# A change to a kernel

A Trainium2 kernel in raw Bass. Each change is traced through the code before it is run; then its result is given, and at the end why.

## The inputs

From the reference program:

~~~python
D_MODEL = 1024
BATCH = 1
SEQ = 256
DEPTH = 2
DEC_BATCH = 8
DEC_SEQ = 1
PAST_LEN = 1024
PAGE_SIZE = 128
N_A_LAYERS = DEPTH // 2
N_B_LAYERS = DEPTH - N_A_LAYERS
D_PLE = 256
D_FF = 2816
EPS = 1e-6
SSM_EXPAND = 2
D_INNER = SSM_EXPAND * D_MODEL
SSM_HEAD_DIM = 64
SSM_HEADS = D_INNER // SSM_HEAD_DIM
SSM_GROUPS = 8
HEADS_PER_GROUP = SSM_HEADS // SSM_GROUPS
D_STATE = 128
CONV_W = 4
CONV_DIM = D_INNER + 2 * SSM_GROUPS * D_STATE
SSD_CHUNK = 128
ATT_HEAD_DIM = 64
ATT_HEADS = D_MODEL // ATT_HEAD_DIM
ATT_KV_HEADS = 4
ATT_GROUP = ATT_HEADS // ATT_KV_HEADS
WINDOW = 128
Q_BLOCK = 128
ROPE_THETA = 10000.0
kernel_name = "yoco_mamba2_swa_sink_macaron_decoder_step"
F32 = jnp.float32
~~~

The reference program's inputs, by name, type and shape:

~~~text
x_prompt: float32 [1, 256, 1024]
x_sample: float32 [8, 1, 1024]
state_ssm: float32 [1, 8, 32, 64, 128]
state_conv: float32 [1, 8, 3, 4096]
cache_k: float32 [8, 128, 4, 64]
cache_v: float32 [8, 128, 4, 64]
p_prompt: float32 [2, 1, 256, 256]
p_sample: float32 [2, 8, 1, 256]
ffn1_norm: float32 [2, 1024]
ffn1_wi: float32 [2, 1024, 5632]
ffn1_wo: float32 [2, 2816, 1024]
mix_norm: float32 [2, 1024]
ffn2_norm: float32 [2, 1024]
ffn2_wi: float32 [2, 1024, 5632]
ffn2_wo: float32 [2, 2816, 1024]
ple_norm: float32 [2, 1024]
ple_gate: float32 [2, 1024, 1024]
ple_proj: float32 [2, 256, 1024]
ssm_in: float32 [1, 1024, 6176]
ssm_conv_w: float32 [1, 4, 4096]
ssm_conv_b: float32 [1, 4096]
ssm_dt_bias: float32 [1, 32]
ssm_a_log: float32 [1, 32]
ssm_d: float32 [1, 32]
ssm_norm: float32 [1, 2048]
ssm_out: float32 [1, 2048, 1024]
kv_norm: float32 [1024]
w_kv: float32 [1024, 512]
k_norm: float32 [64]
w_q: float32 [1, 1024, 1024]
q_norm: float32 [1, 64]
attn_sinks: float32 [1, 16]
w_o: float32 [1, 1024, 1024]
~~~

## The kernel

This version passes the check below. Parts that the changes do not touch are left out, as marked.

~~~python
from contextlib import ExitStack
import numpy as np
import concourse.bass as bass
from concourse import mybir
F32 = mybir.dt.float32
F32R = mybir.dt.float32r
ACT = mybir.ActivationFunctionType
ALU = mybir.AluOpType
AX = mybir.AxisListType
P = 128
D = 1024
KT = D // P
T = 256
SEQS = 8
N = T + SEQS
FT = 2816 // P
EPS = 1e-6
HEADS = 32
XT = 16
# ... lines 20 to 32 left out
A0, _a = {}, 0
for _name, _n in STAGES:
    A0[_name] = _a
# ... lines 36 to 39 left out
NORM = {"f1i0": 0, "sin": 1, "f2i0": 2, "pg0": 3, "f1i1": 4, "q": 5, "f2i1": 6, "pg1": 7}
POOLED = ["sin", "f2i0", "pg0", "f1i1", "q", "f2i1", "pg1"]
XREADY = {"f1i0": 0, "sin": 8, "f2i0": 16, "pg0": 24, "f1i1": 32, "q": 40, "f2i1": 48, "pg1": 56}
HREADY = {"f1o0": 0, "sout": FT, "f2o0": FT + XT, "f1o1": 2 * FT + XT, "o": 3 * FT + XT, "f2o1": 3 * FT + XT + 8}
C_ID, C_TRI, C_ONE, C_BLK, C_ROT, C_COS, C_SIN, C_MASK = 0, 128, 256, 384, 512, 640, 640 + N, 640 + 2 * N
# ... lines 45 to 49 left out
V_CW, V_CB, V_D, V_NG, V_ALOG, V_DTB, V_KN, V_QN, V_SINKD, V_SINK = 72, 200, 232, 248, 264, 265, 266, 267, 268, 269
NV = 269 + AH
# ... lines 52 to 78 left out
def late_unit(n):
    if n < 17:
        return U0["f2i0"] + 10 + 2 * n
    if n < 40:
        return U0["pp0"] + n - 17
# ... lines 84 to 90 stand in the diff
def trunk_kernel(nc, weights, xT, pT, cst, vec, convst, ssm0, kcT, vc_in, ck, cv,
                 y_out, ssm_p, conv_t, kv_p, ssm_s, conv_h, k_old, v_old, kv_new):
    dtx_rows = nc.dram_tensor("dtx_rows", (G, SEQS * 256), F32, kind="Internal").ap()
    stat_rows = nc.dram_tensor("stat_rows", (G, N), F32, kind="Internal").ap()
    with ExitStack() as ctx:
        def sb(name, shape, dt=F32):
            return ctx.enter_context(nc.sbuf_tensor(name, shape, dt))
        def sem(name):
            return ctx.enter_context(nc.semaphore(name))
# ... lines 100 to 106 left out
        with nc.sbuf_tensor("under", [P, 2 * FT * N], F32) as under:
            h0buf = [under[:, o:o + 2048] for o in (0, 8 * N, 22 * N)]
            xraw = under[:, 16 * N:16 * N + 4 * 268].rearrange("p (k n) -> p k n", k=4)
            cbb = [under[:, 16 * N + 1072 + 256 * b:16 * N + 1328 + 256 * b] for b in range(2)]
            isc = under[:, 40 * N:40 * N + 256]
# ... lines 112 to 117 stand in the diff
        xact = sb("xact", [P, CT, N])
        with nc.sbuf_tensor("xh2", [P, KT, N], F32R) as xh2, nc.sbuf_tensor("xl2", [P, KT, N], F32R) as xl2:
            pass
        zs = sb("zs", [P, XT, N])
# ... lines 122 to 126 left out
        vs = sb("vs", [P, NV])
        avec = sb("avec", [P, 1])
        gsq = sb("gsq", [P, 2, N])
        small = sb("small", [P, 1024])
        bank = [ctx.enter_context(nc.psum_tensor(f"bank{b}", [P, 512], F32)) for b in range(4)]
# ... lines 132 to 135 left out
        ident, tri, ones = cs[:, C_ID:C_ID + P], cs[:, C_TRI:C_TRI + P], cs[:, C_ONE:C_ONE + P]
        eps = cs[:, C_EPS:C_EPS + 1]
        blk, rot = cs[:, C_BLK:C_BLK + P], cs[:, C_ROT:C_ROT + P]
        cosT, sinT, mask = cs[:, C_COS:C_COS + N], cs[:, C_SIN:C_SIN + N], cs[:, C_MASK:C_MASK + 384]
        sq3 = sq[:, :].rearrange("p (k n) -> p k n", k=KT)
# ... lines 141 to 144 left out
        a_free = sem("a_free")
# ... lines 146 to 156 left out
        hl_ready = sem("hl_ready")
# ... lines 158 to 165 left out
        dve_step = sem("dve_step")
        pool_step = sem("pool_step")
# ... lines 168 to 224 left out
        head_sq = sem("head_sq")
# ... lines 226 to 235 left out
        m_ready = sem("m_ready")
        r_ready = sem("r_ready")
        q_cos = sem("q_cos")
        q_sin = sem("q_sin")
        roped = sem("roped")
# ... lines 241 to 245 left out
        dec_p = sem("dec_p")
        dec_d = sem("dec_d")
        dec_a = sem("dec_a")
        dec_a_go = sem("dec_a_go")
        s_done = sem("s_done")
        s_max = sem("s_max")
        s_exp = sem("s_exp")
        s_prob = sem("s_prob")
# ... lines 254 to 262 stand in the diff
        block = ctx.enter_context(nc.Block())
        dd = small[0:64, 0:N]
        o_ = N
        dtT = [small[:, o_ + 32 * c:o_ + 32 * c + 32] for c in range(2)]
        o_ += 64
        da4 = [small[:, o_ + P * c:o_ + P * c + P] for c in range(2)]
# ... lines 269 to 302 left out
        pj = [[xact[:, j, :] for j in range(8)], [zs[:, j, :] for j in range(8)]]
        qf, kf, vf = xact[:, 0:8, :], xact[:, 8:10, :], xact[:, 10:12, :]
        xf = xact[:, :, :].rearrange("p k n -> p (k n)")
        vtok = xf[:, 12 * N:12 * N + 512].rearrange("p (c n) -> p c n", c=2)
        kc = xf[:, 14 * N:14 * N + 2048].rearrange("p (k s w) -> p k s w", k=2, s=SEQS)
# ... lines 308 to 320 stand in the diff
            count[0] += 1
            ins.then_inc(step, 1)
            eng.wait_ge(step, count[0])
        @block.sync
        def _(sp):
            sp.dma_start(raw[:, 0, :], weights[0]).then_inc(raw_landed[0], 16)
            sp.dma_start(vs[:, :], vec).then_inc(w_init, 16)
# ... lines 328 to 345 left out
        def _(pe):
# ... lines 347 to 352 left out
            def unit_a(stage, i, j, b_wait=None, x_wait=False, rh=xh, rl=xl, kv_wait=False, banks=4):
                u, _, s = unit(U0[stage], i, j)
                out = bank[(A0[stage] + j) % banks]
                pe.wait_ge(lo_ready, u + 1)
                pe.wait_ge(a_free, A0[stage] + j + 4 * i + 5 - banks)
                if b_wait is not None:
                    pe.wait_ge(b_free, 8 * b_wait + (A0[stage] + j) % 4 + 1)
# ... lines 360 to 410 left out
            def query_unit(t, tiles=range(KT)):
# ... lines 412 to 415 left out
                else:
                    pe.wait_ge(a_free, A0["q"] + t + 3)
# ... lines 418 to 421 left out
            def key_sums():
# ... lines 423 to 425 left out
                pe.matmul(bank[6][:, 0:N], blk, gu[:, 1, :], start=True, stop=True).then_inc(k_sum, 1)
            def key_turn():
# ... lines 428 to 430 left out
                pe.matmul(bank[7][:, 0:N], rot, kf[:, 1, :], start=True, stop=True).then_inc(k_rot, 1)
                for c in range(2):
                    for n_ in range(2):
                        mm = pe.transpose(bank[5][:, 256 * c + 128 * n_:256 * c + 128 * n_ + 128], vf[:, n_, 128 * c:128 * c + 128], ident)
                mm.then_inc(v_tr, 1)
            def turn(t):
                pe.wait_ge(head_sq, t + 1)
                if t == 0:
                    pe.wait_ge(b_free, 8 * 3 + 3)
# ... lines 440 to 445 stand in the diff
            def scores(t):
                pe.wait_ge(roped, t + 1)
# ... lines 448 to 456 left out
                for b in range(2):
                    pe.matmul(bank[4 + b][:, 128:384], qf[halves[b], t, 128:256], kf[halves[b], t // 4, 0:256], start=False, stop=False)
                for b in range(2):
                    mm = pe.matmul(bank[4 + b][:, 0:128], qf[halves[b], t, 0:128], kf[halves[b], t // 4, 0:128], start=False, stop=True)
                mm.then_inc(s_done, 1)
            def transposes(t):
# ... lines 463 to 468 stand in the diff
                mm.then_inc(p_tr, 1)
            def weighted_sum(t):
                pe.wait_ge(p_read, t + 1)
                if t == 0:
                    pe.wait_ge(a_free, A0["q"] + 3 + 4)
                else:
                    pe.wait_ge(hl_ready, HREADY["o"] + t)
                out = [bank[3][64 * b:64 * b + 64, :] for b in range(2)]
                pt = [probs_t[t % 2][:, b, :] for b in range(2)]
                v_ = [slice(64 * (2 * (t // 4) + b), 64 * (2 * (t // 4) + b) + 64) for b in range(2)]
                for b in range(2):
                    pe.matmul(out[b][:, 0:128], vtok[:, 0, v_[b]], pt[b][:, 0:128], start=True, stop=True)
                for b in range(2):
                    pe.matmul(out[b][:, 128:256], vtok[:, 0, v_[b]], pt[b][:, 128:256], start=True, stop=False)
                for b in range(2):
                    mm = pe.matmul(out[b][:, 128:256], vtok[:, 1, v_[b]], pt[b][:, 256:384], start=False, stop=True)
                mm.then_inc(pv_done, 1)
            def decode_scores(kp):
# ... lines 487 to 523 stand in the diff
            def ffn_in(stage, b_wait, aside=None, **ops):
                first_units(stage, b_wait, **ops)
                if aside:
# ... lines 527 to 530 left out
            def unit_b(stage, u, s, kt, where, order, first, hready):
                pe.wait_ge(lo_ready, u + 1)
                pe.wait_ge(hl_ready, hready)
                rh, rl = (hh[:, kt, :], hl[:, kt, :]) if isinstance(kt, int) else (
                    hh[:, bass.ds(kt, 1), :].rearrange("p a n -> p (a n)"), hl[:, bass.ds(kt, 1), :].rearrange("p a n -> p (a n)"))
                for m in order:
                    if first and stage == "f2o0" and m >= 4:
# ... lines 538 to 549 stand in the diff
                pe.wait_ge(lo_ready, U0["sout"] + j + 1)
                pe.wait_ge(hl_ready, HREADY["sout"] + j + 1)
                for m in tiles:
                    mm = split_products(bank[m][:, 0:N], (U0["sout"] + j) % RING, m, hh[:, j, :], hl[:, j, :], j == 0, False)
                if last:
                    mm.then_inc(unit_used, 1)
            def stage_b(stage, n, after, begun=0):
                h0_ = HREADY[stage]
                if not begun:
                    u, _, s = unit(U0[stage], 0, 0)
# ... lines 560 to 562 left out
                with pe.Fori(0, loops) as i:
                    for j in range(begun, RING + begun):
                        u, _, s = unit(U0[stage], i, j)
                        unit_b(stage, u, s, i * RING + j, after, range(8), False, i * RING + (h0_ + j + 1))
                for j in range(begun + loops * RING, n - 2):
                    u, _, s = unit(U0[stage], 0, j)
                    unit_b(stage, u, s, j, after, range(8), False, h0_ + j + 1)
                pe.wait_ge(lo_ready, U0[stage] + n)
                pe.wait_ge(hl_ready, h0_ + n)
# ... lines 572 to 577 left out
            def embed(stage, layer):
                pe.wait_ge(pl_ready, layer + 1)
                for j in range(2):
                    u, _, s = unit(U0[stage], 0, j)
                    pe.wait_ge(lo_ready, u + 1)
                    for m in range(4):
                        if j == 0:
                            if m == 1:
                                pe.wait_ge(dtx_row, 1)
                            pe.wait_ge(a_free, A0[stage] + 1)
                        else:
                            pe.wait_ge(a_free, A0[stage] + m + 1)
# ... lines 590 to 592 left out
            def embed_piece(n):
                j, m = n // 4, n % 4
                pe.wait_ge(pl_ready, 2)
                pe.wait_ge(lo_ready, U0["pp1"] + j + 1)
# ... lines 597 to 607 stand in the diff
            def chunk_in(k):
                g, c = k // 2, k % 2
                r = slice(128 * c, 128 * c + 128)
# ... lines 611 to 617 left out
                pe.transpose(bank[4][:, 384:512], xact[:, 2 * g + 1, r], ident).then_inc(ssd_in, 1)
# ... lines 619 to 627 left out
                pe.matmul(diff, ident_r, mask_r.unsqueeze(1).to_broadcast([P, 4, P]), start=False, stop=True).then_inc(ssd_diff, 1)
# ... lines 629 to 662 left out
            def decode_columns(g):
# ... lines 664 to 669 left out
                c_ = N + 24 * g
# ... lines 671 to 688 left out
            def sin_unit(j):
                u, _, s = unit(U0["sin"], 0, j)
# ... lines 691 to 750 left out
            pe.wait_ge(a_free, A0["f2i0"] + 4)
# ... lines 752 to 780 left out
            for s_ in range(3, PAIRS):
# ... lines 782 to 786 left out
                if s_ >= 4:
                    weighted_sum(s_ - 4)
            scores(5)
            transposes(4)
            turn(7)
            embed_piece(0)
# ... lines 793 to 817 stand in the diff
            stage_b("f2o1", FT, "pg1")
            first_units_p("pg1", 5)
        @block.scalar
        def _(act):
            steps = [0]
            def round_unit(u, q, s):
                act.wait_ge(raw_landed[s], q * 16 + 16)
                act.wait_ge(unit_used, u + 1)
                act.activation(whi[:, s, :], raw[:, s, :], ACT.Copy).then_inc(hi_ready, 1)
            def ahead(stage, i, j):
                if U0[stage] + RING + j < NU:
                    round_unit(*unit(U0[stage] + RING, i, j))
            def late_outers(u):
                for n in range(8 * SEQS):
                    q, k = n // 8, n % 8
                    if k < 4 and late_unit(n) == u:
                        if k == 0:
                            act.wait_ge(late_b_in[q % 2], 16 * (q // 2 + 1))
                        for i in (2 * k, 2 * k + 1):
                            part = late_b(q)[:, 256 * i:256 * i + 256]
                            act.activation(part, part, ACT.Copy, scale=dact[:, q, 0, i:i + 1]).then_inc(late_outer, 1)
# ... lines 839 to 851 left out
            def high_x(m, gain, xh=xh):
                act.activation(xh[:, m, :], x[:, m, :], ACT.Copy, scale=vs[:, gain + m:gain + m + 1]).then_inc(xh_ready, 1)
            def square_x(m):
                act.activation(sq3[:, m, :], x[:, m, :], ACT.Square).then_inc(sq_ready, 1)
# ... lines 856 to 993 left out
            def gather_steps():
                act.wait_ge(dt_d_step, DT_STEPS)
                for q in range(4):
                    r, c = slice(32 * q, 32 * q + 32), slice(66 * q, 66 * q + 66)
                    act.activation(dd[0:32, c], xact[r, 8, 0:66], ACT.Copy)
                    ins = act.activation(dd[32:64, c], xact[r, 14, 0:66], ACT.Copy)
                ins.then_inc(dt_a_step, 1)
            for s_ in range(SLOTS):
# ... lines 1002 to 1027 left out
                if s_ == PRE_AT + 5:
# ... lines 1029 to 1034 left out
                    for b in range(2):
                        hs = slice(64 * b, 64 * b + 64)
                        spread = lambda ps: ps[hs, 0:256].rearrange("p (s k b) -> p b k s", s=SEQS, b=2)[:, b]
                        act.activation(da_d[hs, :, :], spread(bank[6]), ACT.Exp)
                        ins = act.activation(dt_d[hs, :, :], spread(bank[7]), ACT.Copy)
# ... lines 1040 to 1092 left out
            def embed_copy(n):
                j, m = n // 4, n % 4
                if n == 0:
                    act.wait_ge(a_free, A0["pp1"] + 4)
                if m < 3:
                    act.wait_ge(pj_done, 3 * (2 + j) + m + 1)
                else:
                    act.wait_ge(unit_used, U0["pp1"] + j + 1 + RING)
                act.activation(pj[1][n], bank[EMBED_BANK[n]][:, 0:N], ACT.Copy).then_inc(a_free, 1)
# ... lines 1102 to 1104 left out
            def exps(t):
                p = t % 2
                act.wait_ge(s_max, 2 * t + 1)
                for b in range(2):
                    for c in range(2):
                        n_, cols = 2 * c + b, slice(128 * c, 128 + 256 * c)
# ... lines 1111 to 1114 left out
            def copy_turned(t):
                act.wait_ge(p_tr, t + 1)
                act.activation(probs_t[t % 2][:, :, :], turned[:, :, 0:384], ACT.Copy).then_inc(p_read, 1)
            def high_o(t):
                act.wait_ge(pv_done, t + 1)
                act.activation(hh[:, t, 0:T], bank[3][:, 0:T], ACT.Copy).then_inc(hh_ready, 1)
            def decode_exp():
                act.wait_ge(dec_a_go, 1)
                act.activation(dP, dS, ACT.Exp, bias=dm[:, 1:2], accum_out=dm[:, 2:3])
                act.activation(dm[:, 3:4], dm[:, 1:2], ACT.Exp, bias=vs[:, V_SINKD:V_SINKD + 1]).then_inc(dec_a, 1)
# ... lines 1125 to 1129 left out
            act.activation(vtok, bank[5][:, :].rearrange("p (c n) -> p c n", c=2), ACT.Copy).then_inc(v_tok, 1)
            act.activation(ident_r, ident, ACT.Copy)
            act.activation(mask_all, mask, ACT.Copy).then_inc(mask_ready, 1)
# ... lines 1133 to 1135 left out
            for s_ in range(3, PAIRS):
# ... lines 1137 to 1145 left out
                if s_ >= 4:
                    high_o(s_ - 4)
            ahead("q", 0, 7)
            copy_turned(4)
            exps(5)
# ... lines 1151 to 1173 stand in the diff
            ffn_in("f2i1", "f2o1", 3)
            ahead_all("f2o1", FT)
# ... lines 1176 to 1178 left out
        def _(dve):
            steps = [0]
# ... lines 1181 to 1183 left out
            def ahead(stage, i, j):
                if U0[stage] + RING + j < NU:
                    low_unit(*unit(U0[stage] + RING, i, j))
# ... lines 1187 to 1194 left out
            def low_x(m, gain, n_, xh=xh, xl=xl):
                dve.wait_ge(xh_ready, n_ + m + 1)
                dve.scalar_tensor_tensor(out=xl[:, m, :], in0=x[:, m, :], scalar=vs[:, gain + m:gain + m + 1],
                                         in1=xh[:, m, :].bitcast(F32), op0=ALU.mult, op1=ALU.subtract).then_inc(xl_ready, 1)
            def add_b(stage, n, scale, gain, after):
                b = BSTAGE[stage]
                for m in range(KT):
# ... lines 1202 to 1205 left out
                    dve.scalar_tensor_tensor(out=x[:, m, :], in0=bank[m][:, 0:N], scalar=scale, in1=x[:, m, :],
                                             op0=ALU.mult, op1=ALU.add).then_inc(b_free, 1)
# ... lines 1208 to 1286 left out
            def gates(gate, layer, gain):
                def gated_add(j):
# ... lines 1289 to 1291 left out
                    dve.tensor_tensor(x[:, j, :], x[:, j, :], t_, ALU.add).then_inc(x_final, 1)
# ... lines 1293 to 1317 left out
            def key_rope():
                dve.wait_ge(k_rot, 1)
                dve.tensor_tensor(gu[:, 2, :], bank[6][:, 0:N], sinT, ALU.mult)
                link(dve, dve_step, steps, dve.tensor_tensor(gu[:, 3, :], bank[7][:, 0:N], sinT, ALU.mult))
                dve.wait_ge(k_cos, 2)
                for j in range(2):
                    dve.tensor_tensor(kf[:, j, :], gu[:, j, :], gu[:, 2 + j, :], ALU.add).then_inc(k_roped, 1)
            def rope_sin(t):
                dve.wait_ge(rot_done, t + 1)
                if t == 0:
# ... lines 1328 to 1334 stand in the diff
                dve.wait_ge(q_sin, t + 1)
                dve.tensor_tensor(qf[:, t, :], gu[:, t % 2, :], gu[:, 2 + t % 2, :], ALU.add).then_inc(roped, 1)
            dve.sem_inc(a_free, 4)
# ... lines 1338 to 1349 left out
            t_, e_, m_, r_, q_, s2_, a_ = (xact[:, 8 + k, 0:66] for k in range(7))
# ... lines 1351 to 1353 left out
            def dt_take():
                dve.wait_ge(unit_used, U0["sin"] + 1 + RING)
                for q in range(4):
                    r, c = slice(32 * q, 32 * q + 32), slice(66 * q, 66 * q + 66)
                    ins = dve.tensor_tensor(t_[r], bank[0][r, c], rstd[r, c], ALU.mult)
                ins.then_inc(a_free, 1)
                dve.wait_ge(a_free, A0["sin"] + 1 + 4)
# ... lines 1361 to 1396 left out
            def pre_tokens():
                dve.wait_ge(pre_p, 1)
                for c in range(2):
                    dve.tensor_copy(dtT[c], bank[4][:, 64 * c + 32:64 * c + 64])
                    ins = dve.tensor_copy(da4[c].rearrange("p (k h) -> p k h", k=4), bank[4][:, 64 * c:64 * c + 32].unsqueeze(1).to_broadcast([P, 4, HEADS]))
                ins.then_inc(pre_d, 1)
                for k in (0, 32):
                    ins = dve.tensor_tensor(dgl[k:k + 32], ident[k:k + 32, k:k + 32].unsqueeze(1).to_broadcast([32, SEQS, HEADS]),
                                            dd[k:k + 32, T:N].unsqueeze(2).to_broadcast([32, SEQS, HEADS]), ALU.mult)
                ins.then_inc(pre_d, 1)
            def pre_sums():
# ... lines 1408 to 1413 left out
                for k in (32, 96):
                    ins = dve.tensor_tensor(cum4[k:k + 32], bank[2][k:k + 32, 0:256], cum4[k:k + 32].bitcast(F32), ALU.subtract)
                link(dve, dve_step, steps, ins)
            def pre_diff(c):
# ... lines 1418 to 1421 left out
                ins = dve.tensor_scalar(diffL[c][64:128], cum_[64:128], -1.0, None, ALU.mult)
# ... lines 1423 to 1426 left out
            def decode_read(g):
# ... lines 1428 to 1432 left out
                c_ = N + 24 * g
# ... lines 1434 to 1467 left out
            def finish(g):
                dve.wait_ge(ssd_tr, g + 1)
                for n_ in range(2):
                    xt_ = xact[:, 2 * g + n_, 0:T]
                    ins = dve.scalar_tensor_tensor(out=xt_, in0=xt_, scalar=vs[:, V_D + 2 * g + n_:V_D + 2 * g + n_ + 1],
# ... lines 1473 to 1566 left out
            for j in range(4):
                take((kf if j < 2 else vf)[:, j % 2, :], "kv", j)
                ahead("kv", 0, j)
# ... lines 1570 to 1602 stand in the diff
                link(dve, dve_step, steps, dve.reciprocal(dm[:, 4:5], dm[:, 4:5]))
                link(dve, dve_step, steps, dve.tensor_scalar(dP, dP, dm[:, 4:5], None, ALU.mult))
                dve.tensor_scalar(dgP, ident, dP[:, 128:129], None, ALU.mult).then_inc(dec_d, 1)
            def maxima(t):
                p = t % 2
                dve.wait_ge(s_done, t + 1)
                dve.tensor_reduce(mx[p][:, 0:2], scores_[:, :, 0:128], AX.X, ALU.max)
                link(dve, dve_step, steps, dve.tensor_reduce(mx[p][:, 2:4], scores_[:, :, 128:384], AX.X, ALU.max))
                dve.wait_ge(r_ready, t + 1)
                link(dve, dve_step, steps, dve.scalar_tensor_tensor(out=mx[p], in0=mx[p], scalar=-1.0, in1=r4[:, 4 * t:4 * t + 4], op0=ALU.mult, op1=ALU.mult))
                dve.tensor_tensor(nmx[p], mx[p], nsink[:, 4 * t:4 * t + 4], ALU.min).then_inc(s_max, 1)
                dve.wait_ge(s_max, 2 * t + 1)
                dve.tensor_tensor(esi[p], nmx[p], nsink[:, 4 * t:4 * t + 4], ALU.subtract).then_inc(s_max, 1)
            def probabilities(t):
# ... lines 1617 to 1621 left out
                dve.tensor_tensor(probs[p][:, :, 128:384], probs[p][:, :, 128:384], rr[p][:, 2:4].unsqueeze(2).to_broadcast([P, 2, 256]), ALU.mult).then_inc(s_prob, 1)
            def low_o(t):
                dve.wait_ge(hh_ready, HREADY["o"] + t + 1)
                dve.tensor_tensor(hl[:, t, 0:T], bank[3][:, 0:T], hh[:, t, 0:T].bitcast(F32), ALU.subtract).then_inc(hl_ready, 1)
# ... lines 1626 to 1652 left out
            low_o(3)
            ahead("q", 0, 6)
            rope_sin(7)
            rope_add(7)
# ... lines 1657 to 1679 stand in the diff
            ffn_in("f2i1", "f2o1", 3)
            ahead_all("f2o1", FT)
# ... lines 1682 to 1684 left out
        def _(pool):
            steps = [0]
            def add_squares(stage):
                n = 7 * POOLED.index(stage)
                first = 8 * NORM[stage]
                for m in range(1, KT):
                    pool.wait_ge(sq_ready, first + m + 1)
                    if m > 1:
                        pool.wait_ge(sq_pair, n + m - 1)
                    pool.tensor_tensor(sq3[:, 0, :], sq3[:, 0, :], sq3[:, m, :], ALU.add).then_inc(sq_pair, 1)
# ... lines 1695 to 1706 left out
            for k in (1, 2):
                link(pool, pool_step, steps, pool.tensor_tensor(hwork, convs[:, :, k, :], taps(k, 0, G), ALU.mult))
                ins = pool.tensor_tensor(hist, hist, hwork, ALU.add)
                if k == 1:
                    link(pool, pool_step, steps, ins)
            ins.then_inc(hist_ready, 1)
# ... lines 1713 to 1715 left out
            for c in range(2):
                link(pool, pool_step, steps, pool.tensor_copy(diffR[c][64:128].rearrange("p (k l) -> p k l", k=4),
                                                              cs[64:128, C_IND:C_IND + 4].unsqueeze(2).to_broadcast([64, 4, P])))
                ins = pool.tensor_copy(diffL[c][0:64], ones[0:64])
                link(pool, pool_step, steps, ins) if c == 0 else ins.then_inc(pre_const, 1)
# ... lines 1721 to 1788 left out
            def late_load(q):
# ... lines 1790 to 1795 left out
                pool.dma_start(late_b(q), dtx_rows[q:q + 1, :].to_broadcast([P, SEQS * 256])).then_inc(late_b_in[q % 2], 16)
            def late_piece(n):
# ... lines 1798 to 1806 left out
                else:
                    pool.wait_ge(late_scaled, 4 * q + k - 3)
                    pool.wait_ge(late_outer, 8 * q + 2 * (k - 3))
                    pool.tensor_tensor(part, part, late_b(q)[:, cols], ALU.add).then_inc(late_sum, 1)
# ... lines 1811 to 1828 left out
            pool.tensor_scalar(cos_q, cosT, vs[:, V_QN:V_QN + 1], None, ALU.mult)
            pool.tensor_scalar(rot_q, rot, vs[:, V_QN:V_QN + 1], None, ALU.mult).then_inc(q_gains, 1)
            for j in range(2):
                pool.wait_ge(k_norm, j + 1)
                pool.tensor_tensor(gu[:, j, :], kf[:, j, :], cosT, ALU.mult).then_inc(k_cos, 1)
            pool.wait_ge(unit_used, U0["f1o1"] + 4 + RING)
# ... lines 1835 to 1840 stand in the diff
                if t >= 2:
                    pool.wait_ge(roped, t - 1)
                pool.tensor_tensor(gu[:, t % 2, :], qf[:, t, :], cos_q, ALU.mult).then_inc(q_cos, 1)
            def inverse_root(r, m, u, n, done):
                link(pool, pool_step, steps, pool.tensor_tensor(r, m, minus_half[:, 0:n], ALU.pow))
                link(pool, pool_step, steps, pool.tensor_tensor(u, r, r, ALU.mult))
                link(pool, pool_step, steps, pool.tensor_tensor(u, u, m, ALU.mult))
                link(pool, pool_step, steps, pool.tensor_scalar(u, u, -0.5, 1.5, ALU.mult, ALU.add))
                pool.tensor_tensor(r, r, u, ALU.mult).then_inc(done, 1)
            pool.wait_ge(q_gains, 1)
            pool.wait_ge(k_roped, 1)
# ... lines 1852 to 1866 stand in the diff
            pool.dma_start(kv_new[1], vf[:, :, T:N]).then_inc(kv_out, 16)
            add_squares("f2i1")
# ... lines 1869 to 1907 left out
def kernel(**inputs):
# ... lines 1909 to 1925 left out
    fm = lambda r: r.T.reshape(-1, P, r.shape[0]).transpose(1, 0, 2)
# ... lines 1927 to 1929 left out
    v += [columns(a["ssm_conv_w"][0, k])[:, CONV_TILE] for k in range(4)] + [columns(a["ssm_conv_b"][0])[:, CONV_TILE]]
    v += [columns(np.repeat(a["ssm_d"][0], 64)), columns(a["ssm_norm"][0])]
# ... lines 1932 to 1938 stand in the diff
    convst = a["state_conv"][0].reshape(SEQS, 3, CT, P).transpose(3, 2, 1, 0)[:, CONV_TILE]
    ssm0 = a["state_ssm"][0].reshape(SEQS, G, 4, 64, P).transpose(1, 4, 0, 2, 3).reshape(G, P, SEQS * 256)
# ... lines 1941 to 1948 left out
    ins = {k: nc.dram_tensor(k, v_.shape, mybir.dt.from_np(v_.dtype), kind="ExternalInput").ap() for k, v_ in arrays.items()}
# ... lines 1950 to 1969 left out
~~~

## The check

Each version is built for the chip and then run in the instruction-level simulator with its race detector on. The run must end, and the outputs must be finite and agree with the reference within bounds. A version can fail by a data race, a semaphore race, a deadlock, NaN or inf, wrong values, a read of memory that it has not written, or a refusal by the build. The simulator fills memory that was never written with NaN and refuses most reads of bytes that still belong to an earlier tile.

## Change 1, to the kernel above

~~~diff
--- before.py
+++ after.py
@@ -84,7 +84,7 @@
     return U0["f1i1"] + 4 + 5 * (n - 40) // 3
 PAIRS = 8
 QUERY_BANK = [0, 1, 3, 1, 0, 1, 0, 1]
-EMBED_BANK = [0, 1, 2, 4, 5, 2, 4, 5]
+EMBED_BANK = [0, 1, 2, 2, 6, 4, 5, 2]
 FIRST_EMBED_BANK = [4, 5, 6, 7] + [(A0["pp0"] + _m) % 4 for _m in range(4)]
 def unit(base, i, j):
     return base + j + 4 * i, (base + j) // RING + i, (base + j) % RING
@@ -112,6 +112,7 @@
             crow = under[:, 40 * N + 256:40 * N + 768]
             late_b5 = under[:, 36 * N:36 * N + 2048]
             probs = [under[:, 8 * N + 768 * b:8 * N + 768 * b + 768].rearrange("p (b n) -> p b n", b=2) for b in range(2)]
+            spread_q = under[:, 30 * N:34 * N]
             probs_t = [under[:, 8 * N + 1536 + 768 * b:8 * N + 2304 + 768 * b].rearrange("p (b n) -> p b n", b=2) for b in range(2)]
         hh = sb("hh", [P, FT, N], F32R)
         hl = sb("hl", [P, FT, N], F32R)
@@ -254,9 +255,7 @@
         p_tr = sem("p_tr")
         p_read = sem("p_read")
         dec_sq = sem("dec_sq")
-        dec_rs = sem("dec_rs")
-        dec_rm = sem("dec_rm")
-        dec_r = sem("dec_r")
+        dec_q = sem("dec_q")
         dec_o = sem("dec_o")
         dec_l = sem("dec_l")
         pv_done = sem("pv_done")
@@ -308,13 +307,13 @@
         vc = xf[:, 22 * N:22 * N + 2048].rearrange("p (s n) -> p s n", s=SEQS)
         o32 = zs[:, 8, 0:KT * SEQS].rearrange("p (k s) -> p k s", k=KT)
         sq_dec = zs[:, 8, 64:128]
-        row_r, row_m, row_u = (zs[:, 8, 128 + b:129 + b] for b in range(3))
         cos_q, rot_q = xact[:, 30, :], xact[:, 31, 0:P]
         mask_all = hl[:, 17:19, :].rearrange("p k n -> p (k n)")[:, 0:384]
         mx, nmx, esi, es, rs, rr = ([small[:, 8 * n_ + 4 * b:8 * n_ + 4 * b + 4] for b in range(2)] for n_ in range(6))
         m4 = [small[:, 48 + 4 * b:52 + 4 * b] for b in range(2)]
-        r4, u4, minus_half, nsink = small[:, 56:88], small[:, 88:92], small[:, 92:96], small[:, 96:128]
-        dS = small[:, 128:128 + 129]; dP = small[:, 260:260 + 129]; sTd = small[:, 400:528]
+        r4, row_r, nsink = small[:, 56:88], small[:, 88:89], small[:, 96:128]
+        u5, minus_half, m5, row_m = small[:, 400:405], small[:, 405:410], small[:, 410:415], small[:, 414:415]
+        dS = small[:, 128:128 + 129]; dP = small[:, 260:260 + 129]
         prod = small[:, 528:656]; dgP = small[:, 656:784]; pTd = small[:, 784:912]; od = small[:, 912:976]
         dm = small[:, 976:984]
         def link(eng, step, count, ins):
@@ -440,6 +439,11 @@
                     pe.wait_ge(q_gains, 1)
                 else:
                     pe.wait_ge(q_sin, t)
+                if t == PAIRS - 1:
+                    pe.wait_ge(dec_sq, 1)
+                    for b in range(2):
+                        hs = slice(64 * b, 64 * b + 64)
+                        pe.matmul(bank[2][hs, 300:301], sq_dec[hs, :], ones[hs, 0:1], start=True, stop=True)
                 for c in range(2):
                     pe.matmul(bank[2][:, 264 + 2 * c:266 + 2 * c], sq3[:, t, 128 * c:128 * c + 128], blk[:, 0:P:64], start=True, stop=True)
                 pe.matmul(bank[2][:, 0:N], rot_q, qf[:, t, :], start=True, stop=True).then_inc(rot_done, 1)
@@ -463,6 +467,8 @@
                 pe.wait_ge(s_prob, t + 1)
                 if t > 0:
                     pe.wait_ge(p_read, t)
+                if t == PAIRS - 1:
+                    pe.wait_ge(a_free, A0["pp1"] + 4 + 1 + 4)
                 for b in range(2):
                     for n_ in range(3):
                         mm = pe.transpose(bank[6 + b][:, 128 * n_:128 * n_ + 128], probs[t % 2][:, b, 128 * n_:128 * n_ + 128], ident)
@@ -487,37 +493,27 @@
                 if kp == 0:
                     pe.wait_ge(cache_in, 32)
                     pe.wait_ge(a_free, A0["pp1"] + 2 + 4)
-                else:
-                    pe.wait_ge(roped, PAIRS)
+                pe.wait_ge(dec_q, kp + 1)
                 for q in range(SEQS):
                     for b in range(2):
-                        hs = slice(64 * b, 64 * b + 64)
-                        c_ = 8 * q + 4 * kp
-                        mm = pe.matmul(bank[b][:, c_:c_ + 4], kc[hs, kp, q, :], qf[hs, 4 * kp:4 * kp + 4, T + q], start=True, stop=True)
+                        r_, c_ = 64 * b + 32 * kp, 512 * kp + 256 * b + 32 * q
+                        mm = pe.matmul(bank[0][r_:r_ + 32, 0:128], spread_q[:, c_:c_ + 32], kc[:, kp, q, :], start=q == 0, stop=q == SEQS - 1)
                 if kp == 1:
                     mm.then_inc(dec_p, 1)
-            def decode_row_sums():
-                pe.wait_ge(q_sin, PAIRS)
-                pe.wait_ge(dec_sq, 1)
-                for b in range(2):
-                    hs = slice(64 * b, 64 * b + 64)
-                    mm = pe.matmul(bank[2][hs, 300:301], sq_dec[hs, :], ones[hs, 0:1], start=True, stop=True)
-                mm.then_inc(dec_rs, 1)
             def decode_own():
-                pe.wait_ge(dec_d, 2)
-                pe.transpose(bank[0][:, 128:256], sTd, ident)
+                pe.wait_ge(dec_d, 1)
                 pe.matmul(bank[0][0:64, 256:257], prod[0:64, 0:64], ones[0:64, 0:1], start=True, stop=True)
                 pe.matmul(bank[1][64:128, 256:257], prod[64:128, 0:64], ones[64:128, 0:1], start=True, stop=True).then_inc(dec_p, 1)
             def decode_turn():
-                pe.wait_ge(dec_d, 3)
+                pe.wait_ge(dec_d, 2)
                 pe.transpose(bank[0][:, 128:256], dP[:, 0:128], ident)
                 pe.matmul(bank[1][:, 128:256], ones, dgP, start=True, stop=True).then_inc(dec_p, 1)
             def decode_values():
-                pe.wait_ge(dec_d, 4)
+                pe.wait_ge(dec_d, 3)
                 for q in range(SEQS):
                     for kp in range(2):
                         for b in range(2):
-                            c_ = 8 * q + 4 * kp
+                            c_ = 32 * kp + 4 * q
                             mm = pe.matmul(bank[0][64 * b:64 * b + 64, c_:c_ + 4], vc[:, q, 64 * (2 * kp + b):64 * (2 * kp + b) + 64],
                                            pTd[:, 64 * b + c_:64 * b + c_ + 4], start=True, stop=True)
                 mm.then_inc(dec_p, 1)
@@ -538,12 +534,19 @@
                         pe.wait_ge(a_free, A0["pp0"] + m - 4 + 1 + 4)
                     if first and stage == "f2o0" and m < 4:
                         pe.wait_ge(a_free, A0["pp0"] + FIRST_EMBED_BANK.index(m) + 1 + 4)
-                    elif first and m == 0:
+                    elif first and m == 0 and stage != "o":
                         pe.wait_ge(a_free, A0[where] + 4)
                     if first and m == 5 and stage == "f1o1":
                         pe.wait_ge(k_std, 1)
-                    if first and m == 3 and stage == "o":
-                        pe.wait_ge(hl_ready, HREADY[stage] + KT)
+                    if first and stage == "o":
+                        if m in (4, 5):
+                            pe.wait_ge(a_free, A0["pp1"] + (5, 6)[m - 4] + 1 + 4)
+                        elif m == 6:
+                            pe.wait_ge(p_read, PAIRS)
+                        elif m == 2:
+                            pe.wait_ge(a_free, A0["f2i1"] + 4)
+                        elif m == 3:
+                            pe.wait_ge(hl_ready, HREADY[stage] + KT)
                     mm = split_products(bank[m][:, 0:N], s, m, rh, rl, first, False)
                 mm.then_inc(unit_used, 1)
             def sout_part(j, tiles, last=False):
@@ -597,11 +600,13 @@
                 if n < 2:
                     pe.wait_ge(a_free, A0["q"] + 7 + n + 4)
                 elif n == 2:
-                    pe.wait_ge(dec_rm, 1)
-                elif n < 5:
+                    pe.wait_ge(q_sin, PAIRS)
+                elif n in (3, 7):
+                    pe.wait_ge(a_free, A0["pp1"] + (3 if n == 3 else 4) + 4)
+                elif n == 4:
+                    pe.wait_ge(p_read, PAIRS - 1)
+                else:
                     pe.wait_ge(s_exp, PAIRS)
-                else:
-                    pe.wait_ge(a_free, A0["pp1"] + n - 2 + 4)
                 for k in range(2):
                     mm = split_products(bank[EMBED_BANK[n]][:, 0:N], (U0["pp1"] + j) % RING, 2 * m + k, ph[:, k, :], pl[:, k, :], k == 0, k == 1)
                 mm.then_inc(unit_used if m == 3 else pj_done, 1)
@@ -793,25 +798,24 @@
             embed_piece(1)
             weighted_sum(4)
             scores(6)
+            transposes(5)
             decode_scores(0)
             decode_scores(1)
-            decode_row_sums()
-            transposes(5)
+            decode_own()
+            weighted_sum(5)
+            embed_piece(2)
             scores(7)
-            weighted_sum(5)
-            decode_own()
-            embed_piece(2)
             transposes(6)
             embed_piece(3)
             weighted_sum(6)
+            embed_piece(4)
+            decode_turn()
+            decode_values()
             transposes(7)
-            decode_turn()
-            embed_piece(4)
-            decode_values()
+            embed_piece(5)
+            embed_piece(6)
             weighted_sum(7)
-            for n_ in (5, 6, 7):
-                embed_piece(n_)
-            pe.wait_ge(a_free, A0["f2i1"] + 4)
+            embed_piece(7)
             pe.wait_ge(dec_l, 1)
             stage_b("o", 8, "f2i1")
             ffn_in("f2i1", 4)
@@ -1151,23 +1155,24 @@
             embed_copy(0)
             embed_copy(1)
             high_o(4)
+            copy_turned(5)
             exps(6)
-            copy_turned(5)
+            decode_exp()
             high_o(5)
+            embed_copy(2)
+            copy_turned(6)
             exps(7)
-            decode_exp()
-            copy_turned(6)
-            embed_copy(2)
+            embed_copy(3)
             high_o(6)
-            embed_copy(3)
+            embed_copy(4)
             copy_turned(7)
-            embed_copy(4)
+            act.wait_ge(dec_d, 4)
+            act.activation(hh[:, 0:KT, T:N], o32, ACT.Copy).then_inc(dec_o, 1)
+            embed_copy(5)
+            embed_copy(6)
+            high_o(7)
+            embed_copy(7)
             ahead("pp1", 0, 0)
-            high_o(7)
-            act.wait_ge(dec_d, 5)
-            act.activation(hh[:, 0:KT, T:N], o32, ACT.Copy).then_inc(dec_o, 1)
-            for n_ in (5, 6, 7):
-                embed_copy(n_)
             ahead("pp1", 0, 1)
             ahead_all("o", 8)
             split_x(G_F2 + 8, 4, "o", 8)
@@ -1328,7 +1333,9 @@
                     dve.wait_ge(k_roped, 2)
                 if t >= 2:
                     dve.wait_ge(r_ready, t - 1)
-                dve.tensor_scalar(m4[t % 2], bank[2][:, 264:268], 64 * EPS, None, ALU.add).then_inc(m_ready, 1)
+                if t == PAIRS - 1:
+                    dve.tensor_scalar(row_m, bank[2][:, 300:301], 64 * EPS, None, ALU.add)
+                dve.tensor_scalar(m5[:, 0:4] if t == PAIRS - 1 else m4[t % 2], bank[2][:, 264:268], 64 * EPS, None, ALU.add).then_inc(m_ready, 1)
                 dve.tensor_tensor(gu[:, 2 + t % 2, :], bank[2][:, 0:N], sinT, ALU.mult).then_inc(q_sin, 1)
             def rope_add(t):
                 dve.wait_ge(q_cos, t + 1)
@@ -1570,33 +1577,32 @@
             key_norm()
             ahead_all("f1o1", FT)
             add_b("f1o1", FT, 0.5, G_MIX + 8, "q")
-            def decode_step(n_):
-                dve.wait_ge(dec_p, n_)
-                if n_ == 1:
-                    dve.tensor_copy(sTd[:, 0:64], bank[0][:, 0:64])
-                    dve.tensor_copy(sTd[:, 64:128], bank[1][:, 0:64]).then_inc(dec_d, 1)
-                    dve.tensor_tensor(prod.rearrange("p (a b) -> p a b", a=2)[:, 0, :].rearrange("p (s k i) -> p s k i", s=SEQS, k=2),
-                                      qf[:, :, T:N].rearrange("p (k i) s -> p s k i", k=2),
-                                      kf[:, :, T:N].rearrange("p k s -> p s k").unsqueeze(3).to_broadcast([P, SEQS, 2, 4]), ALU.mult).then_inc(dec_d, 1)
-                elif n_ == 2:
-                    dve.wait_ge(dec_r, 1)
-                    dve.tensor_scalar(dS[:, 0:128], bank[0][:, 128:256], row_r, None, ALU.mult)
-                    dve.tensor_scalar(dS[0:64, 128:129], bank[0][0:64, 256:257], row_r[0:64], None, ALU.mult)
-                    link(dve, dve_step, steps, dve.tensor_scalar(dS[64:128, 128:129], bank[1][64:128, 256:257], row_r[64:128], None, ALU.mult))
-                    link(dve, dve_step, steps, dve.tensor_reduce(dm[:, 0:1], dS, AX.X, ALU.max))
-                    link(dve, dve_step, steps, dve.tensor_scalar(dm[:, 0:1], dm[:, 0:1], vs[:, V_SINKD:V_SINKD + 1], None, ALU.max))
-                    dve.tensor_scalar(dm[:, 1:2], dm[:, 0:1], -1.0, None, ALU.mult).then_inc(dec_a_go, 1)
-                elif n_ == 3:
-                    dve.tensor_copy(pTd, bank[0][:, 128:256]).then_inc(dec_d, 1)
-                else:
-                    for b in range(2):
-                        hs = slice(64 * b, 64 * b + 64)
-                        od3 = od[hs, :].rearrange("p (s k i) -> p s k i", s=SEQS, k=2)
-                        link(dve, dve_step, steps, dve.tensor_tensor(od3, bank[1][hs, 128 + 64 * b:192 + 64 * b].rearrange("p (s k i) -> p s k i", s=SEQS, k=2),
-                                                                     vf[hs, :, T:N].rearrange("p k s -> p s k").unsqueeze(3).to_broadcast([64, SEQS, 2, 4]), ALU.mult))
-                        ins = dve.tensor_tensor(o32[hs].rearrange("p (k i) s -> p s k i", k=2), od3,
-                                                bank[0][hs, 0:64].rearrange("p (s k i) -> p s k i", s=SEQS, k=2), ALU.add)
-                    ins.then_inc(dec_d, 1)
+            def decode_products():
+                dve.wait_ge(roped, PAIRS)
+                dve.tensor_tensor(prod[:, 0:64].rearrange("p (k s i) -> p k s i", k=2, s=SEQS),
+                                  qf[:, :, T:N].rearrange("p (k i) s -> p k s i", k=2),
+                                  kf[:, :, T:N].unsqueeze(3).to_broadcast([P, 2, SEQS, 4]), ALU.mult).then_inc(dec_d, 1)
+            def decode_maxima():
+                dve.wait_ge(dec_p, 2)
+                dve.wait_ge(r_ready, PAIRS)
+                dve.tensor_scalar(dS[:, 0:128], bank[0][:, 0:128], row_r, None, ALU.mult)
+                dve.tensor_scalar(dS[0:64, 128:129], bank[0][0:64, 256:257], row_r[0:64], None, ALU.mult)
+                link(dve, dve_step, steps, dve.tensor_scalar(dS[64:128, 128:129], bank[1][64:128, 256:257], row_r[64:128], None, ALU.mult))
+                link(dve, dve_step, steps, dve.tensor_reduce(dm[:, 0:1], dS, AX.X, ALU.max))
+                link(dve, dve_step, steps, dve.tensor_scalar(dm[:, 0:1], dm[:, 0:1], vs[:, V_SINKD:V_SINKD + 1], None, ALU.max))
+                dve.tensor_scalar(dm[:, 1:2], dm[:, 0:1], -1.0, None, ALU.mult).then_inc(dec_a_go, 1)
+            def decode_turned():
+                dve.wait_ge(dec_p, 3)
+                dve.tensor_copy(pTd, bank[0][:, 128:256]).then_inc(dec_d, 1)
+            def decode_outputs():
+                dve.wait_ge(dec_p, 4)
+                for b in range(2):
+                    hs = slice(64 * b, 64 * b + 64)
+                    by_row = lambda a: a.rearrange("p (k s i) -> p k s i", k=2, s=SEQS)
+                    link(dve, dve_step, steps, dve.tensor_tensor(by_row(od[hs, :]), by_row(bank[1][hs, 128 + 64 * b:192 + 64 * b]),
+                                                                 vf[hs, :, T:N].unsqueeze(3).to_broadcast([64, 2, SEQS, 4]), ALU.mult))
+                    ins = dve.tensor_tensor(o32[hs].rearrange("p (k i) s -> p k s i", k=2), by_row(od[hs, :]), by_row(bank[0][hs, 0:64]), ALU.add)
+                ins.then_inc(dec_d, 1)
             def decode_prob():
                 dve.wait_ge(dec_a, 1)
                 link(dve, dve_step, steps, dve.tensor_tensor(dm[:, 4:5], dm[:, 2:3], dm[:, 3:4], ALU.add))
@@ -1657,23 +1663,21 @@
             probabilities(5)
             low_o(4)
             maxima(6)
-            decode_step(1)
-            dve.wait_ge(dec_rs, 1)
-            dve.tensor_scalar(row_m, bank[2][:, 300:301], 64 * EPS, None, ALU.add).then_inc(dec_rm, 1)
+            decode_products()
+            decode_maxima()
             probabilities(6)
+            low_o(5)
             maxima(7)
-            low_o(5)
-            decode_step(2)
+            decode_prob()
+            decode_turned()
             probabilities(7)
-            decode_prob()
             low_o(6)
-            ahead("q", 0, 7)
-            decode_step(3)
-            ahead("pp1", 0, 0)
-            decode_step(4)
-            low_o(7)
+            decode_outputs()
             dve.wait_ge(dec_o, 1)
             dve.tensor_tensor(hl[:, 0:KT, T:N], o32, hh[:, 0:KT, T:N].bitcast(F32), ALU.subtract).then_inc(dec_l, 1)
+            ahead("q", 0, 7)
+            low_o(7)
+            ahead("pp1", 0, 0)
             ahead("pp1", 0, 1)
             ahead_all("o", 8)
             add_b("o", 8, 1.0, G_F2 + 8, "f2i1")
@@ -1835,6 +1839,7 @@
             pool.dma_start(kc, kcT).then_inc(cache_in, 16)
             pool.wait_ge(unit_used, U0["f1o1"] + 12 + RING)
             pool.dma_start(vc, vc_in).then_inc(cache_in, 16)
+            link(pool, pool_step, steps, pool.memset(spread_q, 0.0))
             add_squares("q")
             def query_cos(t):
                 pool.wait_ge(a_free, A0["q"] + t + 1 + 4)
@@ -1852,15 +1857,27 @@
             query_cos(0)
             pool.wait_ge(k_roped, 2)
             query_cos(1)
-            for t in range(PAIRS):
+            def spread_queries(kp):
+                pool.wait_ge(roped, 4 * kp + 4)
+                for b in range(2):
+                    c_ = 512 * kp + 256 * b
+                    ins = pool.tensor_scalar(spread_q[:, c_:c_ + 36 * SEQS].rearrange("p (s w) -> p s w", w=36)[:, :, 0:4],
+                                             qf[:, 4 * kp:4 * kp + 4, T:N].rearrange("p i s -> p s i"), blk[:, 64 * b:64 * b + 1], None, ALU.mult)
+                ins.then_inc(dec_q, 1)
+            for t in range(PAIRS - 1):
                 pool.wait_ge(m_ready, t + 1)
-                inverse_root(r4[:, 4 * t:4 * t + 4], m4[t % 2], u4, 4, r_ready)
+                inverse_root(r4[:, 4 * t:4 * t + 4], m4[t % 2], u5[:, 0:4], 4, r_ready)
                 if t + 2 < PAIRS:
                     query_cos(t + 2)
-            pool.tensor_copy(sq_dec.rearrange("p (s k i) -> p k i s", s=SEQS, k=2),
-                             sq3[:, :, T:N].rearrange("p (k i) s -> p k i s", k=2)).then_inc(dec_sq, 1)
-            pool.wait_ge(dec_rm, 1)
-            inverse_root(row_r, row_m, row_u, 1, dec_r)
+                if t == 4:
+                    spread_queries(0)
+                if t == 5:
+                    pool.wait_ge(head_sq, PAIRS)
+                    pool.tensor_copy(sq_dec.rearrange("p (k s i) -> p k i s", k=2, s=SEQS),
+                                     sq3[:, :, T:N].rearrange("p (k i) s -> p k i s", k=2)).then_inc(dec_sq, 1)
+            spread_queries(1)
+            pool.wait_ge(m_ready, PAIRS)
+            inverse_root(small[:, 84:89], m5, u5, 5, r_ready)
             pool.dma_start(kv_p[0], kf[:, :, 128:256]).then_inc(kv_out, 16)
             pool.dma_start(kv_p[1], vf[:, :, 128:256]).then_inc(kv_out, 16)
             pool.dma_start(kv_new[0], kf[:, :, T:N]).then_inc(kv_out, 16)
@@ -1932,7 +1949,7 @@
     v += [np.tile(a["ssm_a_log"][0], 4)[:, None], np.tile(a["ssm_dt_bias"][0], 4)[:, None]]
     v += [np.tile(a["k_norm"], 2)[:, None], np.tile(a["q_norm"][0], 2)[:, None]]
     sinks = a["attn_sinks"][0]
-    v += [sinks[[(2 * kp + b) * 4 + i for b in range(2) for _ in range(SEQS) for kp in range(2) for i in range(4)]][:, None]]
+    v += [sinks[[(2 * kp + b) * 4 + i for b in range(2) for kp in range(2) for _ in range(SEQS) for i in range(4)]][:, None]]
     v += [np.broadcast_to(sinks[perm][None, :], (P, AH))]
     vec = np.concatenate(v, axis=1)
     assert vec.shape == (P, NV)
~~~

### Trace

1. The hunks in order.
- `EMBED_BANK` becomes `[0, 1, 2, 2, 6, 4, 5, 2]`.
- `spread_q = under[:, 30 * N:34 * N]` is added.
- `dec_rs`, `dec_rm` and `dec_r` go, and `dec_q` comes.
- In `small`, `row_r` is at 88, `u5` at 400, `minus_half` at 405, and `m5` at 410 with `row_m` at 414. `sTd` goes.
- `turn(7)` sums `sq_dec` into bank 2, column 300.
- `transposes(7)` waits for an embed copy.
- `decode_scores` writes rows of bank 0, and the `dec_d` numbers fall by one.
- `unit_b` gets per-bank waits for "o". `embed_piece` gets new waits.
- The PE, ACT and DVE orders are changed.
- `rope_sin(7)` writes `m5`.
- The decode steps are rewritten with rows in (k s i) order.
- Pool gets a memset, `spread_queries`, the `sq_dec` copy and a five-wide root.
- The sink column is reordered.

2. Size and layout of `spread_q`. N is 264, so it has 1056 columns. The largest `c_` is 512+256 = 768, and 768 + 36*8 = 1056, an exact fit. Entry s lies at 36s = 32s+4s, so block q of 32 columns holds its queries at 4q..4q+3 and zeros elsewhere. `link(pool, pool_step, steps, pool.memset(spread_q, 0.0))` writes every byte first. The mask `blk[:, 64 * b:64 * b + 1]` keeps one half of the partitions. Output row 64b+32kp+4s+i follows.

3. Is `spread_q` still in use as something else? `hh` and `hl` are allocated after `under` closes and fit its 44N, so columns 30N..34N are `hl` tiles 8..11. The memset stands after `pool.wait_ge(unit_used, U0["f1o1"] + 12 + RING)`, which means twelve f1o1 units have been used and tiles 8..11 read. `h0buf` ends at 22N+2048 = 7856, below 30N = 7920. `mask_all` begins at tile 17, and `probs` ends below 20N. No other alias whose definition is printed overlaps. Some aliases are left out.

4. Accumulation in bank 0. For kp=0 the two groups, at rows 0 and 64, are open at once, interleaved over q. The Trainium skill's PSUM page states that `first_mm` clears a bank × quadrant, so groups in different quadrants are independent. Rows 32 and 96 are the other two quadrants. Each group starts at q=0 and runs to q=7. The later column-256 matmul clears bits, not data, and nothing accumulates on them afterwards.

5. Row constants. The new `sinks` order is b, kp, s, i. `sq_dec` is (k s i), and `prod` is (k s i) with `qf` viewed as p k s i and `kf` broadcast to [P, 2, 8, 4]. All agree with row 64b+32kp+4s+i. In `decode_values`, `c_ = 32 * kp + 4 * q` agrees as well.

6. The five-wide root. `small[:, 84:89]` is `r4[28:32]` plus `row_r`, and `m5` holds four values plus `row_m`. `row_m` is written by DVE just ahead of the instruction carrying `m_ready`. `u5` 400..405, `minus_half` 405..410 and `m5` 410..415 are disjoint. The `minus_half` fill is in left-out lines.

7. Is there a cycle through `turn(7)`? It waits for `dec_sq`. Pool sends that at t=5, after `m_ready` 6, `query_cos(7)` (which waits for `roped` 6) and `head_sq` 8. None of these visibly needs `turn(7)`. DVE's `rope_sin(7)` then gets `rot_done` 8. No cycle.

8. Decode counts.
- `decode_products` makes `dec_d` 1. `decode_own` makes `dec_p` 2, after `dec_q` 1 and 2 and the embed copies 0 and 1.
- `decode_maxima` needs `r_ready` 8, which Pool's last root gives after `roped` 8. DVE's `rope_add(7)` comes earlier, so this is reachable.
- `decode_exp` follows, and `decode_prob` makes `dec_d` 2.
- `decode_turn` makes `dec_p` 3, `decode_turned` makes `dec_d` 3, `decode_values` makes `dec_p` 4, and `decode_outputs` makes `dec_d` 4. ACT's `act.wait_ge(dec_d, 4)` agrees.

9. The interleave around pairs 6 and 7.
- DVE `maxima(7)` needs `scores(7)`, which follows `weighted_sum(5)` and `embed_piece(2)` on PE. `weighted_sum(5)` needs `copy_turned(5)` and `low_o(4)`, both earlier.
- `weighted_sum(6)` needs `copy_turned(6)` and `low_o(5)`. ACT reaches `copy_turned(6)` after `embed_copy(2)`, and PE has issued that piece.
- `decode_turned` blocks DVE before `probabilities(7)`, but `decode_turn` stands before `transposes(7)` on PE.
- `transposes(7)` needs `embed_copy(4)`, which stands before `copy_turned(7)` on ACT. No cycle.

10. Banks.
- Bank 2: piece 2 waits for `q_sin` 8, piece 3 for copy 2, and piece 7 for copy 3.
- Bank 6: piece 4 waits for `p_read` 7, and `transposes(7)` waits for copy 4.
- Banks 4 and 5: pieces 5 and 6 come after `s_exp` 8.
- Stage "o": bank 4 waits for copy 5, bank 5 for copy 6, bank 6 for `p_read` 8, bank 2 for copy 7, and bank 3 for `hl_ready`. Banks 0 and 1 are covered by `pe.wait_ge(dec_l, 1)`. Bank 7 rests on 6 coming first. The order of the first unit is left out.

11. `decode_outputs`. `by_row = lambda a: a.rearrange("p (k s i) -> p k s i", k=2, s=SEQS)` gives [64, 2, 8, 4]. The product into `od` uses that shape for all operands, and `vf[hs, :, T:N].unsqueeze(3)` broadcasts to [64, 2, 8, 4]. It closes.

12. Does the sum agree too? Its inputs are `by_row(od[hs, :])` and `by_row(bank[0][hs, 0:64])`, walked k, then s, then i. Its output is `o32[hs].rearrange("p (k i) s -> p s k i", k=2)`, with shape [64, 8, 2, 4], walked s, then k, then i. The old code had both sides as p s k i; only the inputs were turned. Counts agree (64 each), the order does not.

13. By hand, as a flat stream: element 4 of the inputs is k=0, s=1, i=0. Element 4 of the output is s=0, k=1, i=0, that is head tile 4 of sequence 0. So sequence 1's tile 0 lands in sequence 0's tile 4. Only a few groups keep their place, the first (0..3) and the last (60..63) among them. `o32` goes to `hh[:, 0:KT, T:N]` and `hl`, and stage "o" multiplies it into the decode columns of `x`. The values are finite but belong to other heads and sequences.

14. The finding is a permuted attention output for the eight decode columns, certain on every schedule. No printed line makes a race or a cycle come first. Whether the builder compares the shapes [64, 8, 2, 4] and [64, 2, 8, 4] is not visible, and the Trainium skill does not say; if it does, the same line is refused at the build. On the printed lines, the forecast is a run that ends with wrong decode outputs.

Verdict before the run: it gives wrong values (chance of passing: 4 in 100).

### Result

The version passed the check. It also gave the right result on a Trainium2 chip.

## Why change 1 passed

A near version failed with a data race:

~~~text
RaceCondition: Serialization hazard (Pool instruction with Q7 core 4 reading SBUF partitions 64-79 then Pool instruction with Q7 core 0 reading SBUF partitions 64-79): the earlier instruction is Pool instruction #300 and engine Pool is only synchronized with Pool instructions through #298 when the current instruction issues; two Q7 cores both reading, or both writing, the same 16 SBUF partitions at the same time can corrupt data and hang the Pool engine (seen on trn2 hardware). Make the Pool engine wait for the earlier instruction's completion before it issues the current one.
Earlier instruction:
[cut]
~~~

From that version to this one:

~~~diff
--- before.py
+++ after.py
@@ -1861,7 +1861,7 @@
                 pool.wait_ge(roped, 4 * kp + 4)
                 for b in range(2):
-                    hs, c_ = slice(64 * b, 64 * b + 64), 512 * kp + 256 * b
-                    ins = pool.tensor_copy(spread_q[hs, c_:c_ + 36 * SEQS].rearrange("p (s w) -> p s w", w=36)[:, :, 0:4],
-                                           qf[hs, 4 * kp:4 * kp + 4, T:N].rearrange("p i s -> p s i"))
+                    c_ = 512 * kp + 256 * b
+                    ins = pool.tensor_scalar(spread_q[:, c_:c_ + 36 * SEQS].rearrange("p (s w) -> p s w", w=36)[:, :, 0:4],
+                                             qf[:, 4 * kp:4 * kp + 4, T:N].rearrange("p i s -> p s i"), blk[:, 64 * b:64 * b + 1], None, ALU.mult)
                 ins.then_inc(dec_q, 1)
             for t in range(PAIRS - 1):
~~~

The easiest place to break is `spread_queries` on Pool. It must put each half of `qf`'s partitions into its own columns of `spread_q`, so partitions 64 to 127 must be reachable for b=1.

The near version did this with `tensor_copy` on `hs`, which for b=1 starts at partition 64. Q7 cores are counted from the operand's start partition, so core 0 then reads partitions 64-79. An earlier instruction starting at 0 reads them with core 4, and the message names exactly that pair of cores. Its #300 is likely `query_cos(6)`: Pool was synchronized only through #298, and after `inverse_root`'s last `link` come one unlinked multiply and then `query_cos`, with no Pool wait on either. `pool.wait_ge(roped, 4 * kp + 4)` does not order it.

This version runs `tensor_scalar` on `spread_q[:, ...]` and `qf[:, ...]` from partition 0, so core k keeps 16k to 16k+15. The half is chosen by `blk[:, 64 * b:64 * b + 1]`, which must be zero on the other half. The zeros it writes there agree with the memset.

The rule comes from the message. The result also needs row order (k s i) to hold through `o32`, which is viewed as "p (k i) s -> p k s i".

The trace in hindsight. Steps 12 and 13 went wrong. They give the new sum's output view as `"p (k i) s -> p s k i"`, which is the order in the removed `decode_step`. The added line in `decode_outputs` reads `o32[hs].rearrange("p (k i) s -> p k s i", k=2)`, shape [64, 2, 8, 4], the same as `by_row`. Flat element 4 is then k=0, s=1, i=0 on both sides, and nothing is permuted. Reading the plus line apart from the minus line would have closed it. Step 14 rests on the misquotation and falls with it, as does its remark about a possible refusal over shapes.

No step asked which partition each new Pool instruction starts from. Step 2 used the mask `blk[:, 64 * b:64 * b + 1]` only for values, and did not see that full-height operands also keep the cores on their partitions. The trace's other closings of `spread_q`'s size, the groups in bank 0 and the decode counts stand.

To carry over. When a change adds Pool instructions on part of the partitions, compare each operand's start partition with those of earlier Pool instructions not yet waited for; a full-height operand with a mask keeps one core per 16 partitions. When a layout is reordered, take each view from the added line, not from the removed one.
